# A change to a kernel

A Trainium2 kernel in Tile for eight cores. Each change is traced through the code before it is run; then its result is given, and at the end why.

## The inputs

From the reference program:

~~~python
D_MODEL = 1024
BATCH = 1
SEQ = 1024
DEPTH = 2
CHUNK = 64
Q_BLOCK = 2 * CHUNK
N_MIXERS = 2
CONV_WIDTH = 3
MIX_WIDTH = D_MODEL
SB_HEADS = 16
SB_HEAD_DIM = MIX_WIDTH // SB_HEADS
N_MEM = 256
MEM_HEADS = 4
MEM_HEAD_DIM = 128
MEM_WIDTH = MEM_HEADS * MEM_HEAD_DIM
IN_WIDTH = 3 * MIX_WIDTH + MEM_WIDTH
OUT_WIDTH = MIX_WIDTH + MEM_WIDTH
D_FF = -(-(8 * D_MODEL) // (3 * 256)) * 256
N_CONV_LAYERS = (DEPTH + N_MIXERS - 1) // N_MIXERS
EPS = 1e-6
kernel_name = "hybrid_shortconv_stickbreaking_memxattn"
_drawn_inputs = setup_float32
def setup_float32(seed: int = 0) -> dict:
    key = jax.random.key(0)
    ks = jax.random.split(key, 13)
    f32 = jnp.float32
    x = jax.random.normal(ks[0], (BATCH, SEQ, D_MODEL), f32)
    mem = jax.random.normal(ks[1], (BATCH, N_MEM, D_MODEL), f32)
    w_in = jax.random.normal(ks[2], (DEPTH, D_MODEL, IN_WIDTH), f32) * D_MODEL ** -0.5
    w_out = jax.random.normal(ks[3], (DEPTH, OUT_WIDTH, D_MODEL), f32) * OUT_WIDTH ** -0.5
    w_mem_kv = jax.random.normal(ks[4], (DEPTH, D_MODEL, 2 * MEM_WIDTH), f32) * D_MODEL ** -0.5
    w_conv = jax.random.normal(ks[5], (N_CONV_LAYERS, CONV_WIDTH, MIX_WIDTH), f32) * CONV_WIDTH ** -0.5
    w_ffn_in = jax.random.normal(ks[6], (DEPTH, D_MODEL, 2 * D_FF), f32) * D_MODEL ** -0.5
    w_ffn_out = jax.random.normal(ks[7], (DEPTH, D_FF, D_MODEL), f32) * D_FF ** -0.5
    g_mix = 1.0 + 0.02 * jax.random.normal(ks[8], (DEPTH, D_MODEL), f32)
    g_mem = 1.0 + 0.02 * jax.random.normal(ks[9], (DEPTH, D_MODEL), f32)
    g_ffn = 1.0 + 0.02 * jax.random.normal(ks[10], (DEPTH, D_MODEL), f32)
    g_q = 1.0 + 0.02 * jax.random.normal(ks[11], (DEPTH, MEM_HEAD_DIM), f32)
    g_k = 1.0 + 0.02 * jax.random.normal(ks[12], (DEPTH, MEM_HEAD_DIM), f32)
    return {"x": x, "mem": mem, "w_in": w_in, "w_out": w_out, "w_mem_kv": w_mem_kv,
            "w_conv": w_conv, "w_ffn_in": w_ffn_in, "w_ffn_out": w_ffn_out,
            "g_mix": g_mix, "g_mem": g_mem, "g_ffn": g_ffn, "g_q": g_q, "g_k": g_k}
def setup_float32(seed=0):
    import zlib
    import numpy as np
    out = dict(_drawn_inputs(seed))
    spreads = {}
    factors = {'g_mem': 8.0, 'g_ffn': 3.366, 'g_q': 8.0, 'g_k': 8.0}
    for name, (base, spread) in spreads.items():
        noise = np.random.default_rng([zlib.crc32(name.encode()), seed]).standard_normal(out[name].shape)
        drawn = base * np.exp(spread * noise) if base else spread * noise
        out[name] = __import__('jax').numpy.asarray(drawn.astype(out[name].dtype))
    for name, factor in factors.items():
        out[name] = (out[name] * factor).astype(out[name].dtype)
    return out
def setup_inputs():
    return {k: jnp.asarray(v).astype(jnp.bfloat16) for k, v in setup_float32(0).items()}
~~~

## The kernel

This version passes the check below. Parts that the changes do not touch are left out, as marked.

~~~python
from concourse import mybir
import concourse.bass as bass
BF = mybir.dt.bfloat16
F32 = mybir.dt.float32
I32 = mybir.dt.int32
AF = mybir.ActivationFunctionType
ALU = mybir.AluOpType
AX = mybir.AxisListType
ALL = ("core_a", "core_b", "hbm")
EPS = 1e-6
NEG = -1e30
def input_shard_spec():
# ... lines 13 to 17 left out
def kernel(tc, ins, outs):
    nc = tc.nc
    x, mem = ins["x"][0], ins["mem"][0]
    out = outs[0][0]
    pid = nc.partition_id()
    par = pid % 2
# ... lines 24 to 26 left out
    dv, ac, pe, gp, sp = nc.vector, nc.scalar, nc.tensor, nc.gpsimd, nc.sync
    with tc.sbuf_pool(name="wts", bufs=1) as wp, \
# ... lines 29 to 31 left out
        def acc(name="acc"):
            return pp.tile([128, 512], F32, name=name, tag="acc", bufs=5)
        def small(shape, dt, name="sm"):
            return pp.tile(shape, dt, name=name, tag="sm", bufs=3)
        xrt = ap.tile([128, 16, 512], BF, name="xrt")
        xr = [xrt[:, 8 * h:8 * h + 8, :] for h in range(2)]
        xv = xrt[:].rearrange("p a b -> p (a b)").rearrange("p (R k f) -> p R k f", R=8, k=8)
        x1 = [ap.tile([128, 8, 512], BF, name=f"x1{h}") for h in range(2)]
        hb = [[ap.tile([128, 8, 512], BF, name=f"hb{h}{t}") for t in range(3)] for h in range(2)]
        mx = [hb[h][0] for h in range(2)]
        mo = [hb[h][1][:].rearrange("p a b -> p (a b)").rearrange("p (t r f) -> p t r f", t=2, r=8) for h in range(2)]
        ssx = ap.tile([128, 8], F32, name="ssx")
        ssr = [[ap.tile([128, 8, 4], F32, name=f"ssr{h}{i}") for i in range(3)] for h in range(2)]
        def flat(t, lo, n):
            return t[:, lo:lo + n, :].rearrange("p a b -> p (a b)")
        identf = ap.tile([128, 128], F32, name="identf")
        ident = ap.tile([128, 128], BF, name="ident")
        negm = ap.tile([128, 128], BF, name="negm")
        ntri = ap.tile([128, 128], BF, name="ntri")
        nones = ap.tile([128, 128], BF, name="nones")
        onesb = ap.tile([128, 1], BF, name="onesb")
        c128 = ap.tile([128, 1], F32, name="c128")
        for t in (ident, identf):
            dv.memset(t[:], 0.0)
            gp.affine_select(t[:], t[:], pattern=[[-1, 128]], compare_op=ALU.not_equal, fill=1.0, base=0, channel_multiplier=1)
        dv.memset(negm[:], 0.0)
# ... lines 58 to 71 stand in the diff
        nsem = [0]
        def bcast(dst, src, pattern, mode="repeat"):
            s = cc.sems[nsem[0]]
# ... lines 75 to 92 stand in the diff
            raw = wk.tile([128, 8, 256], BF, name="kvraw", tag="kvraw", bufs=1)
            if after is not None:
                gate(raw, after)
            for s in range(2):
                sp.dma_start(
# ... lines 98 to 119 stand in the diff
                gate(t, after)
            sp.dma_start(out=t[:], in_=ins["w_out"][l].rearrange("(k p) n -> p k n", p=128))
            return t
        def load_f1(l, after=None):
            t = wp.tile([128, 8, 768], BF, name="wf1", tag="wf1")
            if after is not None:
                gate(t, after)
            for s in range(2):
                sp.dma_start(out=t[:, :, s * 256:(s + 1) * 256],
                             in_=ins["w_ffn_in"][l][:, bass.ds(pid * 256 + s * 2816, 256)].rearrange("(k p) n -> p k n", p=128))
            for s in range(2):
                sp.dma_start(out=t[:, :, 512 + s * 128:640 + s * 128],
                             in_=ins["w_ffn_in"][l][:, bass.ds(ch2 * 128 + s * 2816, 128)].rearrange("(k p) n -> p k n", p=128))
            return t
        def load_f2(l, after=None):
            t = wp.tile([128, 22, 128], BF, name="wf2", tag="wf2")
            if after is not None:
# ... lines 137 to 169 stand in the diff
            ps = acc("warm")
            for _ in range(n):
                pe.matmul(ps[:], wz[:, 0:128], wz[:], start=True, stop=True)
        warm(7)
# ... lines 174 to 180 stand in the diff
                pe.transpose(tp[:, k, :], memn[:, t, k * 128:(k + 1) * 128], ident[:])
            dv.tensor_copy(memT[:, :, t * 128:(t + 1) * 128], tp[:])
        def fold_tiles():
            return [wk.tile([128, 8, 256], BF, name=n, tag=n, bufs=1) for n in ("kvhi", "kvlo")]
        def fold_lo(l, raw, hi, lo, k):
            dv.scalar_tensor_tensor(lo[:, k, :], in0=raw[:, k, :], scalar=gmemf[:, l, k:k + 1], in1=hi[:, k, :], op0=ALU.mult, op1=ALU.subtract)
        def mem_kv(l, fold):
            vh = ap.tile([128, 2, 128], BF, name=f"vh{l}")
            vl = ap.tile([128, 2, 128], BF, name=f"vl{l}") if l == 0 else None
            khT = ap.tile([128, 256], F32, name=f"khT{l}")
# ... lines 191 to 217 stand in the diff
                dv.tensor_scalar(kn[:], pss[t][:, 0:128], rk[:, t:t + 1], None, op0=ALU.mult)
                kns.append(kn)
            yield
            for t in range(2):
                tp = small([128, 128], F32, "tpk")
                pe.transpose(tp[:], kns[t][:], identf[:])
                dv.tensor_scalar(khT[:, t * 128:(t + 1) * 128], tp[:], gqk[:, l:l + 1], None, op0=ALU.mult)
            yield
        xo = [ap.tile([128, 512], F32, name=f"xo{h}") for h in range(2)]
        xog = [ap.tile([128, 512], F32, name=f"xog{h}") for h in range(2)]
        def split_cols(cols):
            hl = wk.tile([128, 2, 4], BF, name="hl", tag="hl", bufs=2)
            dv.tensor_copy(hl[:, 0, :], cols[:, 0:4])
            dv.tensor_tensor(hl[:, 1, :], cols[:, 0:4], hl[:, 0, :], op=ALU.subtract)
            return hl
        def spread_hl(hl, name):
            ps = small([128, 512], F32, "spr")
            for t in range(4):
                for i in range(2):
                    pe.matmul(ps[:, t * 128:(t + 1) * 128], hl[:, i, t:t + 1].to_broadcast([128, 128]), ident[:],
                              start=i == 0, stop=i == 1)
            b = wk.tile([128, 512], F32, name=name, tag="rb", bufs=3)
            ac.copy(b[:], ps[:])
# ... lines 241 to 259 stand in the diff
            return [xq[:, k, :] for k in range(8)]
        def qproj(ws, xq):
            q = acc("q")
            n = 0
            for w in ws:
                for k in range(8):
# ... lines 266 to 271 stand in the diff
            sq = wk.tile([128, 256], F32, name="sqq", tag="sqq", bufs=1)
# ... lines 273 to 279 stand in the diff
                pe.matmul(mp[:, t:t + 1], sq[:, t * 128:(t + 1) * 128], c128[:], start=True, stop=True)
            s = small([128, 2, 256], F32, "sc")
            for t in range(2):
# ... lines 283 to 290 stand in the diff
            dv.scalar_tensor_tensor(nb[:], in0=mxs[:], scalar=-1.0, in1=rq[:], op0=ALU.mult, op1=ALU.mult)
            p32 = wk.tile([128, 2, 256], F32, name="p32", tag="p32", bufs=1)
            sm = wk.tile([128, 2], F32, name="sm", tag="smx", bufs=2)
            for t in range(2):
                ac.activation(p32[:, t, :], s[:, t, :], AF.Exp, bias=nb[:, t:t + 1], scale=rq[:, t:t + 1], accum_out=sm[:, t:t + 1])
            yield
            rs = wk.tile([128, 2], F32, name="rs", tag="rs", bufs=2)
            dv.reciprocal(rs[:], sm[:])
            pb = wk.tile([128, 2, 256], BF, name="pb", tag="pb", bufs=1)
            for t in range(2):
                dv.tensor_scalar(pb[:, t, :], p32[:, t, :], rs[:, t:t + 1], None, op0=ALU.mult)
            yield
            tp = small([128, 2, 256], BF, "tpp")
            for t in range(2):
                for j in range(2):
                    pe.transpose(tp[:, j, t * 128:(t + 1) * 128], pb[:, t, j * 128:(j + 1) * 128], ident[:])
            pT = wk.tile([128, 2, 256], BF, name="pT", tag="pT", bufs=1)
# ... lines 308 to 329 stand in the diff
                pe.matmul(ps[:], w[:, k, s * 128:(s + 1) * 128], rhs(h, k), start=k == 0, stop=k == 7)
            return ps
        def from_x0(h, k):
            return xv[:, 4 * h:4 * h + 4, k, :]
        def from_xr(h, k):
            return xr[h][:, k, :]
        def from_x1(h, k):
            return x1[h][:, k, :]
        def outproj(l, h, cell):
            ps = cell["ps"] = acc()
            nm = 2 if l == 0 else 1
            for k in range(8):
                pe.matmul(ps[:], wout[l][:, k, :], mx[h][:, k, :], start=k == 0, stop=False)
            yield
            for i in range(nm):
                for k in range(4):
                    pe.matmul(ps[:], wout[l][:, 8 + k, :], mo[h][:, i, 2 * k:2 * k + 2, :], start=False, stop=i == nm - 1 and k == 3)
            yield
        def residual(h, cell, gi, gnext, dst, i):
            ps = cell["ps"]
            snd = wk.tile([128, 512], BF, name="snd", tag="snd", bufs=2)
            dv.scalar_tensor_tensor(snd[:], in0=ps[:], scalar=gf[:, gi:gi + 1], in1=xog[h][:], op0=ALU.mult, op1=ALU.add)
            bcast(dst[h][:], snd[:], "R p f -> S p R f")
            dv.tensor_tensor(xo[h][:], ps[:], xo[h][:], op=ALU.add)
            sq = wk.tile([128, 512], BF, name="sq", tag="sq", bufs=2)
            ac.activation(sq[:], xo[h][:], AF.Square)
            if gnext is not None:
                ac.activation(xog[h][:], xo[h][:], AF.Copy, scale=gf[:, gnext:gnext + 1])
            yield
            mp = small([128, 4], F32, "ssp")
            for t in range(4):
                pe.matmul(mp[:, t:t + 1], sq[:, t * 128:(t + 1) * 128], onesb[:], start=True, stop=True)
            s4 = wk.tile([128, 4], F32, name="s4", tag="s4", bufs=2)
            dv.tensor_copy(s4[:], mp[:])
            bcast(ssr[h][i][:], s4[:], "R p f -> S p R f")
            yield
        rbs = {}
        def ffn_in(l, h, i):
            cols = [(0, 2), (1, 3), (4, 5)]
            for t in range(3):
# ... lines 370 to 374 left out
                rb = rbs[h]
                g1 = wk.tile([128, 512], F32, name="g1", tag="g1", bufs=2)
# ... lines 377 to 379 left out
                u1 = wk.tile([128, 512], F32, name="u1", tag="u1", bufs=2)
                dv.tensor_tensor(u1[:], u[:], rb[:], op=ALU.mult)
                hh = wk.tile([128, 512], BF, name="hh", tag="hh", bufs=3)
                dv.tensor_tensor(hh[:], s[:], u1[:], op=ALU.mult)
                bcast(hb[h][t][:], hh[:], "R p f -> S p R f")
                yield
        def ffn_out(l, h, cell, c0=0, c1=512):
            ps = cell["ps"] = acc()
            parts = [(2 * r + t, t, r) for t in range(2) for r in range(8)] + [(16 + r, 2, r) for r in range(6)]
            for n, (c, t, r) in enumerate(parts):
                if n in (8, 16):
                    yield
                pe.matmul(ps[:, 0:c1 - c0], wf2[l][:, c, :], hb[h][t][:, r, c0:c1], start=n == 0, stop=n == 21)
            yield
        def run(g, n=None):
            i = 0
            for _ in g:
                i += 1
                if i == n:
# ... lines 399 to 430 stand in the diff
            pe.transpose(tp[:, k, :], xown[:, k * 128:(k + 1) * 128], ident[:])
        dv.tensor_copy(xs[:, 0:4, :], tp[:, 0:4, :])
# ... lines 433 to 545 stand in the diff
        load_q(1, wq1[:])
        next(g_kv1)
        fa = ffn_in(0, 0, 0)
        next(fa)
        next(rbb)
        run(fa)
        wout.append(load_out(1, after=xo[1][:, 0:1]))
        fb = ffn_in(0, 1, 0)
# ... lines 554 to 560 stand in the diff
        run(fb)
        ob = ffn_out(0, 1, cb)
        qp = wk.tile([128, 2, 512], BF, name="qp", tag="kvhi", bufs=1)
        kTt = wk.tile([128, 2, 512], BF, name="kT", tag="kvlo", bufs=1)
        vvt = wk.tile([128, 2, 8, 128], BF, name="vv", tag="kvraw", bufs=1)
        gp.memset(vvt[:], 0.0)
        qT = [qp[:, h, :] for h in range(2)]
        kT = [kTt[:, h, :] for h in range(2)]
        vv = [vvt[:, a, :, :] for a in range(2)]
        def in1(h):
            qq = qproj([wq1], xq_copy(1, h))
            q = q_evac(qq)
            yield
            qs = proj(h, win1, 0, from_xr)
            m, r = recv_stats(h, 1)
            rb = spread(r, f"rb_1{h}")
            dv.scalar_tensor_tensor(qT[h], in0=qs[:], scalar=0.125, in1=rb[:], op0=ALU.mult, op1=ALU.mult)
            yield
            ks = proj(h, win1, 1, from_xr)
            dv.tensor_tensor(kT[h], ks[:], rb[:], op=ALU.mult)
            yield
            ma = memattn(1, h, q, m)
# ... lines 583 to 595 left out
        def attn(h):
# ... lines 597 to 602 left out
                extra = wk.tile([128, 4, 512], BF, name="extra", tag="extra", bufs=1)
# ... lines 604 to 639 left out
            for n, (a, j) in enumerate(units):
# ... lines 641 to 643 left out
                ps = pss[a]
                more = R[a, j] is not None
                pe.matmul(ps[:, lo[j]:512], ntri[:], spt[a, j][:, lo[j]:512], start=False, stop=not more)
                if more:
                    pe.matmul(ps[:, lo[j + 1]:512], nones[:], R[a, j][:, lo[j + 1]:512], start=False, stop=True)
                at = wk.tile([128, 512], BF, name="at", tag="at", bufs=3)
                ac.activation(at[:, lo[j]:512], ps[:, lo[j]:512], AF.Exp)
                pend.append((at, a, j))
                if n >= 2:
                    av(n - 2)
                if n % 2:
                    yield
            for n in (2 * nj - 2, 2 * nj - 1):
                av(n)
            mt = wk.tile([128, 512], BF, name="mt", tag="mt", bufs=2)
            dv.tensor_copy(mt[:], o[:])
            bcast(mx[h][:], mt[:], "R p f -> S p R f")
        next(ob)
        ia = in1(0)
# ... lines 663 to 669 stand in the diff
        run(at0, 2)
        next(ia)
        next(rbb)
        run(at0, 2)
        next(ma)
        next(ma)
# ... lines 676 to 681 left out
        mb, q = next(ib)
        wf1.append(load_f1(1, after=q[0][:, 0:1]))
        at1 = attn(1)
        run(at1, 2)
        next(ib)
        run(at1, 2)
        ca, cb = {}, {}
        oa = outproj(1, 0, ca)
# ... lines 690 to 696 stand in the diff
        run(at1, 2)
        next(mb)
        next(ra)
        run(at1)
# ... lines 701 to 707 stand in the diff
        run(fa)
        fb = ffn_in(1, 1, 2)
        run(fb, 4)
        tp = small([128, 4, 128], F32, "tpxo")
        for t in range(4):
            pe.transpose(tp[:, t, :], xo[1][:, t * 128:(t + 1) * 128], identf[:])
        xot = wk.tile([128, 4, 128], F32, name="xot", tag="rb", bufs=3)
        dv.tensor_copy(xot[:], tp[:])
        def send_out(h, t0, ft, nt):
            fin = flat(xr[h], 2 * t0, 2 * nt)
            bcast(fin.rearrange("p (t r f) -> p t r f", t=nt, r=8), ft[:], "R p t f -> S p t R f")
            r0 = h * 512 + t0 * 128
            sp.dma_start(out=out[r0:r0 + nt * 128, :].rearrange("(t p) f -> p t f", p=128),
                         in_=fin.rearrange("p (t f) -> p t f", t=nt))
        def final_tok(t0, nt):
            ps = [acc() for _ in range(nt)]
            parts = [(2 * r + t, t, r) for t in range(2) for r in range(8)] + [(16 + r, 2, r) for r in range(6)]
            def mm(i, lo, hi):
# ... lines 726 to 739 left out
        dv.tensor_tensor(xf[:], ca["ps"][:], xo[0][:], op=ALU.add)
        next(fb)
        tp = small([128, 4, 128], BF, "tpf")
# ... lines 743 to 755 left out
~~~

## The check

Each version is built for the chip and then run in the instruction-level simulator with its race detector on. The run must end, and the outputs must be finite and agree with the reference within bounds. A version can fail by a data race, a semaphore race, a deadlock, NaN or inf, wrong values, a read of memory that it has not written, or a refusal by the build. The simulator fills memory that was never written with NaN and refuses most reads of bytes that still belong to an earlier tile. Tile gives a tile its slot at its first write; tiles of one tag take their slots in the order in which the code first writes them, while other ready work may be reordered; a deadlock over slots is found when the kernel is built.

## Change 1, to the kernel above

~~~diff
--- before.py
+++ after.py
@@ -58,14 +58,21 @@
         gp.affine_select(negm[:], negm[:], pattern=[[1, 128]], compare_op=ALU.is_gt, fill=NEG, base=0, channel_multiplier=-1)
         dv.memset(nones[:], -1.0)
         gp.affine_select(ntri[:], nones[:], pattern=[[-1, 128]], compare_op=ALU.is_ge, fill=0.0, base=0, channel_multiplier=1)
-        dv.memset(onesb[:], 1.0)
+        dv.memset(onesb[:], 1.0 / 1024)
         dv.memset(c128[:], 1.0 / 128)
-        memx = wk.tile([128, 4, 512], BF, name="memx", tag="extra", bufs=1)
-        memn = flat(memx, 0, 4).rearrange("p (t d) -> p t d", t=2)
-        ac.dma_start(out=memn, in_=mem.rearrange("(t p) d -> p t d", p=128))
+        xown = flat(x1[0], 6, 2)
+        sp.dma_start(out=xown, in_=x[bass.ds(pid * 128, 128), :])
+        grow = ap.tile([34, 128], BF, name="grow")
+        ac.dma_start(out=grow[0:16, :], in_=ins["g_mem"].rearrange("l (k p) -> (l k) p", p=128))
+        ac.dma_start(out=grow[16:24, :], in_=ins["g_mix"][0].rearrange("(k p) -> k p", p=128))
+        ac.dma_start(out=grow[24:26, :], in_=ins["g_ffn"][:, bass.ds(pid * 128, 128)])
+        ac.dma_start(out=grow[26:27, :], in_=ins["g_mix"][1:2, bass.ds(pid * 128, 128)])
+        ac.dma_start(out=grow[27:29, :], in_=ins["g_q"][:, :])
+        ac.dma_start(out=grow[29:31, :], in_=ins["g_k"][:, :])
+        ac.dma_start(out=grow[31:34, :], in_=ins["w_conv"][0])
         shared = [xrt[:]] + [t[:] for t in x1 + hb[0] + hb[1] + ssr[0] + ssr[1] + [ssx]]
         NS = 40
-        msched = tc.manual_schedule(engines={mybir.EngineType.PE, mybir.EngineType.Activation, mybir.EngineType.DVE, mybir.EngineType.SP})
+        msched = tc.manual_schedule(engines={mybir.EngineType.PE, mybir.EngineType.Activation, mybir.EngineType.DVE, mybir.EngineType.SP, mybir.EngineType.Pool})
         msched.__enter__()
         cctx = tc.collective(replica_groups=[list(range(8))], shared_outs=shared, sems=NS)
         cc = cctx.__enter__()
@@ -75,18 +82,6 @@
             nsem[0] += 1
             inc = cc.remote_dma_broadcast_einops(dst, src, remote_sem=s, **{mode: pattern})
             cc.wait_inc(s, inc, acquire=[dst])
-        gmix0 = ap.tile([128, 8], BF, name="gmix0")
-        gmemb = ap.tile([128, 2, 8], BF, name="gmemb")
-        gown = ap.tile([128, 8], BF, name="gown")
-        wcv = ap.tile([128, 3], BF, name="wcv")
-        with nc.allow_non_contiguous_dma(reason="small per-feature vectors"):
-            ac.dma_start(out=gmemb[:], in_=ins["g_mem"].rearrange("l (k p) -> p l k", p=128))
-            ac.dma_start(out=gmix0[:], in_=ins["g_mix"][0].rearrange("(k p) -> p k", p=128))
-            for i, src in enumerate((ins["g_ffn"][0, bass.ds(pid * 128, 128)], ins["g_mix"][1, bass.ds(pid * 128, 128)],
-                                     ins["g_ffn"][1, bass.ds(pid * 128, 128)], ins["g_q"][0], ins["g_k"][0],
-                                     ins["g_q"][1], ins["g_k"][1])):
-                gp.dma_start(out=gown[:, i:i + 1], in_=src.unsqueeze(1))
-            gp.dma_start(out=wcv[:], in_=ins["w_conv"][0].rearrange("t c -> c t"))
         def gate(t, src):
             dv.tensor_copy(t[:, 0, 0:1], src)
         def load_kv(l, after=None):
@@ -98,22 +93,18 @@
                     out=raw[:, :, s * 128:(s + 1) * 128],
                     in_=ins["w_mem_kv"][l][:, bass.ds(head * 128 + s * 512, 128)].rearrange("(k p) n -> p k n", p=128))
             return raw
-        xown = flat(x1[0], 6, 2)
-        sp.dma_start(out=xown, in_=x[bass.ds(pid * 128, 128), :])
-        kvraw0 = load_kv(0)
         def load_q(l, t):
             sp.dma_start(out=t, in_=ins["w_in"][l][:, bass.ds(head * 128 + 3072, 128)].rearrange("(k p) n -> p k n", p=128))
-        wq0r = flat(x1[1], 0, 2).rearrange("p (k n) -> p k n", k=8)
-        load_q(0, wq0r)
+        def load_in_part(l, t, s):
+            sp.dma_start(out=t[:, :, s * 128:(s + 1) * 128],
+                         in_=ins["w_in"][l][:, bass.ds(pid * 128 + s * 1024, 128)].rearrange("(k p) n -> p k n", p=128))
         def load_in(l, after=None):
             t = wp.tile([128, 8, 384], BF, name=f"win{l}")
             if after is not None:
                 gate(t, after)
             for s in range(3):
-                sp.dma_start(out=t[:, :, s * 128:(s + 1) * 128],
-                             in_=ins["w_in"][l][:, bass.ds(pid * 128 + s * 1024, 128)].rearrange("(k p) n -> p k n", p=128))
+                load_in_part(l, t, s)
             return t
-        win0 = load_in(0)
         def load_out(l, after=None):
             t = wp.tile([128, 12, 128], BF, name=f"wout{l}")
             if after is not None:
@@ -137,33 +128,16 @@
                 gate(t, after)
             sp.dma_start(out=t[:], in_=ins["w_ffn_out"][l].rearrange("(k p) n -> p k n", p=128))
             return t
-        wout = [load_out(0)]
-        kvraw1 = load_kv(1)
-        wf1 = [load_f1(0)]
-        wf2 = [load_f2(0)]
-        def rsqrt_ops(t, n, name, steps=3):
-            y = wk.tile([128, 8], F32, name="nw_y", tag="nw_y", bufs=4)
-            a = wk.tile([128, 8], F32, name="nw_a", tag="nw_a", bufs=4)
-            i = wk.tile([128, 8], I32, name="nw_i", tag="nw_i", bufs=4)
+        def rsqrt(t, shift, n, name):
             r = ap.tile([128, n], F32, name=name)
-            ops = [lambda: dv.tensor_scalar(i[:, :n], t.bitcast(I32), 1, None, op0=ALU.logical_shift_right),
-                   lambda: dv.tensor_scalar(y[:, :n].bitcast(I32), i[:, :n], -1.0, float(0x5F3759DF), op0=ALU.mult, op1=ALU.add)]
-            for s in range(steps):
-                dst = r[:, :] if s == steps - 1 else y[:, :n]
-                ops += [lambda: dv.scalar_tensor_tensor(a[:, :n], in0=y[:, :n], scalar=-0.5, in1=y[:, :n], op0=ALU.mult, op1=ALU.mult),
-                        lambda: dv.tensor_tensor(a[:, :n], a[:, :n], t, op=ALU.mult),
-                        lambda dst=dst: dv.scalar_tensor_tensor(dst, in0=a[:, :n], scalar=1.5, in1=y[:, :n], op0=ALU.add, op1=ALU.mult)]
-            return r, ops
+            gp.tensor_scalar(r[:], t, shift, -0.5, op0=ALU.add, op1=ALU.pow)
+            return r
         def weave(*lists):
             lists = [list(x) for x in lists]
             while any(lists):
                 for x in lists:
                     if x:
                         x.pop(0)()
-        def rsqrt(t, n, name, steps=3):
-            r, ops = rsqrt_ops(t, n, name, steps)
-            weave(ops)
-            return r
         wz = wk.tile([128, 512], BF, name="wz", tag="mt", bufs=2)
         dv.memset(wz[:], 0.0)
         def warm(n):
@@ -174,7 +148,6 @@
         memT = ap.tile([128, 8, 256], BF, name="memT")
         mmean = ap.tile([128, 2], F32, name="mmean")
         kvs = {}
-        fills = {}
         def mem_T(t):
             tp = small([128, 8, 128], BF, "tpm")
             for k in range(8):
@@ -191,27 +164,30 @@
             ks = ap.tile([128, 2], F32, name=f"ks{l}")
             kvs[l] = (khT, vh, vl)
             pss = []
-            mm = [small([128, 256], F32, "kvps") for t in range(2)]
+            kps = acc("kvps")
+            mm = [kps[:, t * 256:(t + 1) * 256] for t in range(2)]
             for i, w in enumerate(fold):
-                for t in range(2):
-                    for k in range(8):
-                        pe.matmul(mm[t][:], memT[:, k, t * 128:(t + 1) * 128], w[:, k, :], start=i == 0 and k == 0, stop=i == 1 and k == 7)
+                for k in range(8):
+                    for t in range(2):
+                        pe.matmul(mm[t], memT[:, k, t * 128:(t + 1) * 128], w[:, k, :], start=i == 0 and k == 0 and t == 0, stop=i == 1 and k == 7)
+                if i == 0:
+                    yield
             yield
             for t in range(2):
                 ps = mm[t]
                 kv = wk.tile([128, 256], F32, name="kvf", tag="kvf", bufs=2)
-                ac.copy(kv[:], ps[:])
+                ac.copy(kv[:], ps)
                 junk = wk.tile([128, 128], F32, name="junk2", tag="junk2", bufs=2)
-                ac.activation(junk[:], kv[:, 0:128], AF.Square, accum_out=ks[:, t:t + 1])
+                ac.activation(junk[:], kv[:, 0:128], AF.Square, scale=128 ** -0.5, accum_out=ks[:, t:t + 1])
                 dv.tensor_scalar(vh[:, t, :], kv[:, 128:256], mrstd[:, t:t + 1], None, op0=ALU.mult)
                 if l == 0:
                     dv.scalar_tensor_tensor(vl[:, t, :], in0=kv[:, 128:256], scalar=mrstd[:, t:t + 1], in1=vh[:, t, :],
                                             op0=ALU.mult, op1=ALU.subtract)
                 pss.append(kv)
             yield
-            dv.scalar_tensor_tensor(ks[:], in0=ks[:], scalar=1.0 / 128, in1=meps[:], op0=ALU.mult, op1=ALU.add)
-            rk, ops = rsqrt_ops(ks[:], 2, f"rk{l}")
-            weave(ops, *fills.pop(("kv", l), []))
+            rk = ap.tile([128, 2], F32, name=f"rk{l}")
+            for t in range(2):
+                gp.tensor_scalar(rk[:, t:t + 1], ks[:, t:t + 1], meps[:, t:t + 1], -0.5, op0=ALU.add, op1=ALU.pow)
             kns = []
             for t in range(2):
                 kn = wk.tile([128, 128], F32, name="kn", tag="kn", bufs=2)
@@ -241,19 +217,17 @@
             return b
         def spread(cols, name):
             return spread_hl(split_cols(cols), name)
-        def stats(ss, name):
-            n = 8 if name == "x" else 4
-            m = ap.tile([128, n], F32, name="m_" + name)
-            dv.tensor_scalar(m[:], ss, 1.0 / 1024, EPS, op0=ALU.mult, op1=ALU.add)
-            return m, rsqrt(m[:], n, "r_" + name, steps=2)
         def recv_stats(h, i):
             ss = wk.tile([128, 4], F32, name="ss4", tag="ss4", bufs=2)
             dv.tensor_reduce(ss[:], ssr[h][i][:].rearrange("p r t -> p t r"), axis=AX.X, op=ALU.add)
-            return stats(ss[:], f"{i}{h}")
+            r = rsqrt(ss[:], EPS, 4, f"r_{i}{h}")
+            m = ap.tile([128, 4], F32, name=f"m_{i}{h}")
+            dv.tensor_scalar(m[:], ss[:], EPS, None, op0=ALU.add)
+            return m, r
         def xq_copy(l, h):
             if l == 0:
-                xq = wk.tile([128, 2, 8, 128], BF, name="xq", tag="xq", bufs=1)
-                dv.tensor_copy(xq[:], xv[:, bass.ds(par * 2 + 4 * h, 2), :, :])
+                xq = flat(hb[h][2], 0, 4).rearrange("p (t k f) -> p t k f", t=2, k=8)
+                gp.tensor_copy(xq, xv[:, bass.ds(par * 2 + 4 * h, 2), :, :])
                 return [xq[:, :, k, :] for k in range(8)]
             xq = wk.tile([128, 8, 256], BF, name="xq", tag="xq", bufs=1)
             dv.tensor_copy(xq[:], xr[h][:, :, bass.ds(par * 256, 256)])
@@ -266,6 +240,11 @@
                     pe.matmul(q[:, 0:256], w[:, k, :], xq[k], start=n == 0, stop=n == 8 * len(ws) - 1)
                     n += 1
             return q
+        def q_evac0(q, qf, sq, h):
+            c = slice(256 * h, 256 * h + 256)
+            ac.copy(qf[:, c], q[:, 0:256])
+            ac.activation(sq[:, c], q[:, 0:256], AF.Square)
+            return qf[:, c], sq[:, c]
         def q_evac(q):
             qf = wk.tile([128, 256], F32, name="qf", tag="qf", bufs=1)
             ac.copy(qf[:], q[:, 0:256])
@@ -273,7 +252,7 @@
             ac.activation(sq[:], q[:, 0:256], AF.Square)
             return qf, sq
         def memattn(l, h, qq, m):
-            khT, vh, vl = kvs[l]
+            khT, vh, _ = kvs[l]
             qf, sq = qq
             mp = small([128, 2], F32, "mp")
             for t in range(2):
@@ -283,8 +262,7 @@
                 pe.matmul(s[:, t, :], qf[:, t * 128:(t + 1) * 128], khT[:], start=True, stop=True)
             tt = wk.tile([128, 2], F32, name="tt", tag="tt", bufs=2)
             dv.scalar_tensor_tensor(tt[:], in0=m[:, bass.ds(par * 2, 2)], scalar=EPS, in1=mp[:], op0=ALU.mult, op1=ALU.add)
-            rq, ops = rsqrt_ops(tt[:], 2, f"rq{l}{h}")
-            weave(ops, *fills.pop(("q", l, h), []))
+            rq = rsqrt(tt[:], 0.0, 2, f"rq{l}{h}")
             mxs = wk.tile([128, 2], F32, name="mxs", tag="mxs", bufs=2)
             dv.reduce_max(mxs[:], s[:], axis=AX.X)
             nb = wk.tile([128, 2], F32, name="nb", tag="nb", bufs=2)
@@ -308,22 +286,68 @@
             dv.tensor_copy(pT[:], tp[:])
             yield
             o = small([128, 256], F32, "o")
-            vs = [vh, vl] if vl is not None else [vh]
-            n = 0
-            for v in vs:
-                for j in range(2):
-                    pe.matmul(o[:], v[:, j, :], pT[:, j, :], start=n == 0, stop=n == 2 * len(vs) - 1)
-                    n += 1
-            if l == 0:
+            for j in range(2):
+                pe.matmul(o[:], vh[:, j, :], pT[:, j, :], start=j == 0, stop=j == 1)
+            ms = wk.tile([128, 256], BF, name="ms1", tag="ms", bufs=2)
+            ac.copy(ms[:], o[:])
+            bcast(mo[h][:, 0], ms[:], "R p f -> S p R f")
+            yield
+        def memattn0(q, m):
+            khT, vh, vl = kvs[0]
+            mp = small([128, 4], F32, "mp")
+            s = []
+            for h in range(2):
+                qf, sq = q[h]
+                for t in range(2):
+                    pe.matmul(mp[:, 2 * h + t:2 * h + t + 1], sq[:, t * 128:(t + 1) * 128], c128[:], start=True, stop=True)
+            tt = wk.tile([128, 4], F32, name="tt0", tag="tt0", bufs=1)
+            mxs = wk.tile([128, 4], F32, name="mxs0", tag="mxs0", bufs=1)
+            nb = wk.tile([128, 4], F32, name="nb0", tag="nb0", bufs=1)
+            sm = wk.tile([128, 4], F32, name="sm0", tag="sm0", bufs=1)
+            rs = wk.tile([128, 4], F32, name="rs0", tag="rs0", bufs=1)
+            for h in range(2):
+                dv.scalar_tensor_tensor(tt[:, 2 * h:2 * h + 2], in0=m[:, bass.ds(par * 2 + 4 * h, 2)], scalar=EPS,
+                                        in1=mp[:, 2 * h:2 * h + 2], op0=ALU.mult, op1=ALU.add)
+            rq = rsqrt(tt[:], 0.0, 4, "rq0")
+            for h in range(2):
+                sc = small([128, 2, 256], F32, "sc")
+                s.append(sc)
+                for t in range(2):
+                    pe.matmul(sc[:, t, :], q[h][0][:, t * 128:(t + 1) * 128], khT[:], start=True, stop=True)
+                dv.reduce_max(mxs[:, 2 * h:2 * h + 2], sc[:], axis=AX.X)
+            yield
+            dv.scalar_tensor_tensor(nb[:], in0=mxs[:], scalar=-1.0, in1=rq[:], op0=ALU.mult, op1=ALU.mult)
+            p32 = [wk.tile([128, 2, 256], F32, name="p320", tag="g1", bufs=2) for h in range(2)]
+            for h in range(2):
+                for t in range(2):
+                    c = slice(2 * h + t, 2 * h + t + 1)
+                    ac.activation(p32[h][:, t, :], s[h][:, t, :], AF.Exp, bias=nb[:, c], scale=rq[:, c], accum_out=sm[:, c])
+            yield
+            pb = [wk.tile([128, 2, 256], BF, name="pb0", tag="hh", bufs=3) for h in range(2)]
+            for h in range(2):
+                dv.reciprocal(rs[:, 2 * h:2 * h + 2], sm[:, 2 * h:2 * h + 2])
+                for t in range(2):
+                    dv.tensor_scalar(pb[h][:, t, :], p32[h][:, t, :], rs[:, 2 * h + t:2 * h + t + 1], None, op0=ALU.mult)
+            yield
+            for h in range(2):
+                tp = small([128, 2, 256], BF, "tpp")
+                for t in range(2):
+                    for j in range(2):
+                        pe.transpose(tp[:, j, t * 128:(t + 1) * 128], pb[h][:, t, j * 128:(j + 1) * 128], ident[:])
+                pT = wk.tile([128, 2, 256], BF, name="pT0", tag="snd", bufs=2)
+                dv.tensor_copy(pT[:], tp[:])
+                yield
+                o = small([128, 256], F32, "o")
+                n = 0
+                for v in (vh, vl):
+                    for j in range(2):
+                        pe.matmul(o[:], v[:, j, :], pT[:, j, :], start=n == 0, stop=n == 3)
+                        n += 1
                 ms = wk.tile([128, 2, 256], BF, name="ms0", tag="ms", bufs=2)
                 ac.copy(ms[:, 0, :], o[:])
                 dv.tensor_tensor(ms[:, 1, :], o[:], ms[:, 0, :], op=ALU.subtract)
                 bcast(mo[h], ms[:], "R p t f -> S p t R f")
-            else:
-                ms = wk.tile([128, 256], BF, name="ms1", tag="ms", bufs=2)
-                ac.copy(ms[:], o[:])
-                bcast(mo[h][:, 0], ms[:], "R p f -> S p R f")
-            yield
+                yield
         def proj(h, w, s, rhs):
             ps = acc()
             for k in range(8):
@@ -399,32 +423,9 @@
                     return
         halo = ap.tile([128, 2, 2], F32, name="halo")
         dv.memset(halo[:, 0, :], 0.0)
-        raws = []
-        def conv_a(h, rb, p0, p1):
-            rb2, b, t1 = [flat(x1[h], 2 * i, 2).bitcast(F32) for i in range(3)]
-            ops = [lambda: dv.tensor_tensor(rb2, rb[:], rb[:], op=ALU.mult),
-                   lambda: dv.tensor_tensor(b, p0[:], rb[:], op=ALU.mult),
-                   lambda: dv.tensor_tensor(t1, p1[:], rb2, op=ALU.mult)]
-            return (b, t1, rb2), ops
-        def conv_b(h, bt, p2):
-            b, t1, _ = bt
-            y = wk.tile([128, 514], F32, name="y", tag="y", bufs=1)
-            dv.tensor_copy(y[:, 0:2], halo[:, h, :])
-            dv.tensor_tensor(y[:, 2:514], p2[:], t1, op=ALU.mult)
-            if h == 0:
-                dv.tensor_copy(halo[:, 1, :], y[:, 512:514])
-            c = flat(x1[h], 6, 2).bitcast(F32)
-            ac.activation(c, y[:, 2:514], AF.Copy, scale=wcf[:, 2:3])
-            mt = wk.tile([128, 512], BF, name="mt", tag="mt", bufs=2)
-            def finish():
-                dv.tensor_tensor(mt[:], c, b, op=ALU.mult)
-                bcast(mx[h][:], mt[:], "R p f -> S p R f")
-            def keep():
-                dv.tensor_copy(xo[h][:].rearrange("p (t f) -> p t f", t=4).unsqueeze(2), xv[:, 4 * h:4 * h + 4, bass.ds(pid, 1), :])
-                ac.activation(xog[h][:], xo[h][:], AF.Copy, scale=gf[:, 0:1])
-            return [lambda: dv.scalar_tensor_tensor(c, in0=y[:, 1:513], scalar=wcf[:, 1:2], in1=c, op0=ALU.mult, op1=ALU.add),
-                    lambda: dv.scalar_tensor_tensor(c, in0=y[:, 0:512], scalar=wcf[:, 0:1], in1=c, op0=ALU.mult, op1=ALU.add),
-                    finish, keep]
+        win0 = wp.tile([128, 8, 384], BF, name="win0")
+        for i in range(2):
+            load_in_part(0, win0, i)
         xs = flat(x1[0], 4, 2).rearrange("p (k f) -> p k f", k=8)
         tp = small([128, 8, 128], BF, "tpx")
         for k in range(8):
@@ -433,113 +434,163 @@
         ac.copy(xs[:, 4:8, :], tp[:, 4:8, :])
         for i in range(2):
             bcast(xv[:, :, 4 * i:4 * i + 4, :], xs[:, 4 * i:4 * i + 4, :], "R p k f -> S p R k f")
+        gate(win0[:, :, 256:384], xs[:, 4, 0:1])
+        load_in_part(0, win0, 2)
         sx = wk.tile([128, 1], F32, name="sx", tag="s4", bufs=2)
-        ac.activation(flat(x1[1], 2, 2), xown, AF.Square, accum_out=sx[:])
+        ac.activation(flat(x1[1], 2, 2), xown, AF.Square, scale=1.0 / 32, accum_out=sx[:])
         bcast(ssx[:].unsqueeze(2), sx[:], "R p f -> S p R f")
-        gmemf = ap.tile([128, 2, 8], F32, name="gmemf")
-        dv.tensor_copy(gmemf[:], gmemb[:])
-        gmixf = ap.tile([128, 8], F32, name="gmixf")
-        dv.tensor_copy(gmixf[:], gmix0[:])
+        memx = wk.tile([128, 4, 512], BF, name="memx", tag="extra", bufs=1)
+        memn = flat(memx, 0, 4).rearrange("p (t d) -> p t d", t=2)
+        sp.dma_start(out=memn, in_=mem.rearrange("(t p) d -> p t d", p=128))
+        kvraw0 = load_kv(0)
+        wq0r = flat(x1[1], 0, 2).rearrange("p (k n) -> p k n", k=8)
+        load_q(0, wq0r)
+        wout = [load_out(0)]
+        kvraw1 = load_kv(1)
+        wf1 = [load_f1(0)]
+        wf2 = [load_f2(0)]
+        tp = small([128, 34], BF, "tpg")
+        pe.transpose(tp[:], grow[:], ident[0:34, 0:34])
+        gall = ap.tile([128, 34], F32, name="gall")
+        dv.tensor_copy(gall[:], tp[:])
+        gmemf = gall[:, 0:16].rearrange("p (l k) -> p l k", l=2)
+        gmixf, gf, wcf = gall[:, 16:24], gall[:, 24:27], gall[:, 31:34]
+        warm(10)
+        for k in range(8):
+            dv.tensor_scalar(win0[:, k, 0:256], win0[:, k, 0:256], gmixf[:, k:k + 1], None, op0=ALU.mult)
+        for k in range(8):
+            ac.activation(win0[:, k, 256:384], win0[:, k, 256:384], AF.Copy, scale=gmixf[:, k:k + 1])
+        gqk = ap.tile([128, 2], F32, name="gqk")
+        dv.scalar_tensor_tensor(gqk[:], in0=gall[:, 27:29], scalar=128 ** -0.5, in1=gall[:, 29:31], op0=ALU.mult, op1=ALU.mult)
+        P = {}
+        def pj(h, s, i):
+            if i == 0:
+                P[h, s] = acc()
+            for k in range(4 * i, 4 * i + 4):
+                pe.matmul(P[h, s][:], win0[:, k, s * 128:(s + 1) * 128], from_x0(h, k), start=k == 0, stop=k == 7)
+        for h, i in ((0, 0), (0, 1), (1, 0), (1, 1), (0, 2)):
+            pj(h, i, 0)
+        pj(0, 0, 1)
+        pj(0, 1, 1)
+        pj(0, 2, 1)
+        rall = rsqrt(ssx[:], EPS, 8, "r_x")
+        mall = ap.tile([128, 8], F32, name="m_x")
+        gp.tensor_scalar(mall[:], ssx[:], EPS, None, op0=ALU.add)
+        xq = [xq_copy(0, h) for h in range(2)]
+        hl = [split_cols(rall[:, 4 * h:4 * h + 4]) for h in range(2)]
+        def spread0(h):
+            ps = small([128, 512], F32, "spr")
+            for t in range(4):
+                for i in range(2):
+                    pe.matmul(ps[:, t * 128:(t + 1) * 128], hl[h][:, i, t:t + 1].to_broadcast([128, 128]), ident[:],
+                              start=i == 0, stop=i == 1)
+            rb2, rb = [flat(x1[h], 2 * i, 2).bitcast(F32) for i in range(2)]
+            ac.copy(rb, ps[:])
+            ac.activation(rb2, ps[:], AF.Square)
+            return rb, rb2
+        conv = {}
+        def conv_a(h, r):
+            rb, rb2 = r
+            b = flat(x1[h], 4, 2).bitcast(F32)
+            t1 = rb2
+            dv.tensor_tensor(t1, P[h, 1][:], rb2, op=ALU.mult)
+            y = wk.tile([128, 514], F32, name="y", tag="y", bufs=1)
+            dv.tensor_copy(y[:, 0:2], halo[:, h, :])
+            dv.tensor_tensor(y[:, 2:514], P[h, 2][:], t1, op=ALU.mult)
+            if h == 0:
+                dv.tensor_copy(halo[:, 1, :], y[:, 512:514])
+            dv.tensor_tensor(b, P[h, 0][:], rb, op=ALU.mult)
+            c = flat(x1[h], 6, 2).bitcast(F32)
+            ac.activation(c, y[:, 2:514], AF.Copy, scale=wcf[:, 2:3])
+            conv[h] = (y, b, c)
+        def conv_b(h):
+            y, b, c = conv[h]
+            dv.scalar_tensor_tensor(c, in0=y[:, 1:513], scalar=wcf[:, 1:2], in1=c, op0=ALU.mult, op1=ALU.add)
+            dv.scalar_tensor_tensor(c, in0=y[:, 0:512], scalar=wcf[:, 0:1], in1=c, op0=ALU.mult, op1=ALU.add)
+            mt = wk.tile([128, 512], BF, name="mt", tag="mt", bufs=2)
+            dv.tensor_tensor(mt[:], c, b, op=ALU.mult)
+            bcast(mx[h][:], mt[:], "R p f -> S p R f")
+        def keep(h):
+            dv.tensor_copy(xo[h][:].rearrange("p (t f) -> p t f", t=4).unsqueeze(2), xv[:, 4 * h:4 * h + 4, bass.ds(pid, 1), :])
+            ac.activation(xog[h][:], xo[h][:], AF.Copy, scale=gf[:, 0:1])
+        r0 = spread0(0)
+        pj(1, 0, 1)
+        pj(1, 1, 1)
         mem_T(0)
         mem_T(1)
-        warm(4)
         hi0, lo0 = fold_tiles()
+        conv_a(0, r0)
+        pj(1, 2, 0)
+        pj(1, 2, 1)
+        r1 = spread0(1)
         for k in range(0, 8, 2):
             ac.activation(hi0[:, k, :], kvraw0[:, k, :], AF.Copy, scale=gmemf[:, 0, k:k + 1])
         for k in range(1, 8, 2):
             dv.tensor_scalar(hi0[:, k, :], kvraw0[:, k, :], gmemf[:, 0, k:k + 1], None, op0=ALU.mult)
+        for k in (1, 3, 5, 7):
+            fold_lo(0, kvraw0, hi0, lo0, k)
+        conv_b(0)
+        for k in (0, 2, 4, 6):
+            fold_lo(0, kvraw0, hi0, lo0, k)
         for t in range(2):
             junk = flat(x1[1], 4 + 2 * t, 2)
-            ac.activation(junk, memn[:, t, :], AF.Square, accum_out=mmean[:, t:t + 1])
+            ac.activation(junk, memn[:, t, :], AF.Square, scale=1.0 / 32, accum_out=mmean[:, t:t + 1])
+        mrstd = rsqrt(mmean[:], EPS, 2, "mrstd")
+        meps = ap.tile([128, 2], F32, name="meps")
+        gp.tensor_scalar(meps[:], mmean[:], EPS, EPS, op0=ALU.add, op1=ALU.mult)
         g_kv0 = mem_kv(0, (hi0, lo0))
-        meps = ap.tile([128, 2], F32, name="meps")
-        mrstd, mops = rsqrt_ops(mmean[:], 2, "mrstd")
-        for k in (1, 3, 5, 7):
-            fold_lo(0, kvraw0, hi0, lo0, k)
-        weave([lambda: dv.tensor_scalar(mmean[:], mmean[:], 1.0 / 1024, EPS, op0=ALU.mult, op1=ALU.add)] + mops,
-              [lambda k=k: fold_lo(0, kvraw0, hi0, lo0, k) for k in (0, 2, 4, 6)])
-        dv.tensor_scalar(meps[:], mmean[:], EPS, None, op0=ALU.mult)
+        next(g_kv0)
         next(g_kv0)
         wq0 = [wp.tile([128, 8, 128], BF, name=f"wq0{i}") for i in range(2)]
         for k in range(8):
             g = gmixf[:, k:k + 1]
             ac.activation(wq0[0][:, k, :], wq0r[:, k, :], AF.Copy, scale=g)
             dv.scalar_tensor_tensor(wq0[1][:, k, :], in0=wq0r[:, k, :], scalar=g, in1=wq0[0][:, k, :], op0=ALU.mult, op1=ALU.subtract)
-        xqa = xq_copy(0, 0)
-        q = qproj(wq0, xqa)
-        for k in range(8):
-            g = gmixf[:, k:k + 1]
-            dv.tensor_scalar(win0[:, k, 0:256], win0[:, k, 0:256], g, None, op0=ALU.mult)
-            gp.tensor_scalar(win0[:, k, 256:384], win0[:, k, 256:384], g, None, op0=ALU.mult)
-        gf = ap.tile([128, 8], F32, name="gf")
-        dv.tensor_copy(gf[:, 0:7], gown[:, 0:7])
-        wcf = ap.tile([128, 3], F32, name="wcf")
-        dv.tensor_copy(wcf[:], wcv[:])
-        gqk = ap.tile([128, 2], F32, name="gqk")
-        for l in range(2):
-            dv.scalar_tensor_tensor(gqk[:, l:l + 1], in0=gf[:, 3 + 2 * l:4 + 2 * l], scalar=128 ** -0.5,
-                                    in1=gf[:, 4 + 2 * l:5 + 2 * l], op0=ALU.mult, op1=ALU.mult)
         next(g_kv0)
-        q = q_evac(q)
-        p0 = proj(0, win0, 0, from_x0)
-        p1 = proj(0, win0, 1, from_x0)
-        mall = ap.tile([128, 8], F32, name="m_x")
-        rall, rops = rsqrt_ops(mall[:], 8, "r_x", steps=2)
-        mop = lambda: dv.tensor_scalar(mall[:], ssx[:], 1.0 / 1024, EPS, op0=ALU.mult, op1=ALU.add)
-        fills["kv", 0] = [[mop] + rops]
+        qf = wk.tile([128, 512], F32, name="qf0", tag="u1", bufs=2)
+        sq = wk.tile([128, 512], F32, name="sq0", tag="u1", bufs=2)
+        qs = []
+        q0 = qproj(wq0, xq[0])
+        qs.append(q_evac0(q0, qf, sq, 0))
+        q1 = qproj(wq0, xq[1])
+        conv_a(1, r1)
         next(g_kv0)
-        hl0 = split_cols(rall[:, 0:4])
-        hl1 = split_cols(rall[:, 4:8])
         next(g_kv0)
-        rb0 = spread_hl(hl0, "rb_x0")
-        ma = memattn(0, 0, q, mall[:, 0:4])
-        bt0, ops = conv_a(0, rb0, p0, p1)
-        xqs = []
-        fills["q", 0, 0] = [[lambda: xqs.append(xq_copy(0, 1))] + ops]
+        qs.append(q_evac0(q1, qf, sq, 1))
         hi1, lo1 = fold_tiles()
+        ma = memattn0(qs, mall)
+        next(ma)
+        conv_b(1)
         for k in range(8):
             ac.activation(hi1[:, k, :], kvraw1[:, k, :], AF.Copy, scale=gmemf[:, 1, k:k + 1])
-        next(ma)
-        p2 = proj(0, win0, 2, from_x0)
-        rest = conv_b(0, bt0, p2)
-        q = qproj(wq0, xqs[0])
-        next(ma)
-        weave(rest)
-        q = q_evac(q)
-        p0 = proj(1, win0, 0, from_x0)
-        next(ma)
-        for k in range(0, 4):
-            fold_lo(1, kvraw1, hi1, lo1, k)
-        rb1 = spread_hl(hl1, "rb_x1")
-        next(ma)
-        mb = memattn(0, 1, q, mall[:, 4:8])
-        bt1, ops = conv_a(1, rb1, p0, None)
-        fills["q", 0, 1] = [ops[:2] + [lambda k=k: fold_lo(1, kvraw1, hi1, lo1, k) for k in range(4, 8)]]
-        next(mb)
-        p1 = proj(1, win0, 1, from_x0)
-        next(mb)
-        dv.tensor_tensor(bt1[1], p1[:], bt1[2], op=ALU.mult)
-        p2 = proj(1, win0, 2, from_x0)
-        weave(conv_b(1, bt1, p2))
         ca, cb = {}, {}
         oa, ob = outproj(0, 0, ca), outproj(0, 1, cb)
         next(oa)
-        next(mb)
-        next(mb)
+        next(ma)
+        for h in range(2):
+            keep(h)
+        next(ma)
+        g_kv1 = mem_kv(1, (hi1, lo1))
+        next(g_kv1)
+        next(ma)
+        for k in range(8):
+            fold_lo(1, kvraw1, hi1, lo1, k)
+        next(ma)
+        next(ma)
+        next(ma)
+        next(ob)
+        next(g_kv1)
         msched.__exit__(None, None, None)
         msched = tc.manual_schedule(engines={mybir.EngineType.PE, mybir.EngineType.SP})
         msched.__enter__()
         next(oa)
-        ra = residual(0, ca, 0, 1, x1, 0)
+        ra = residual(0, ca, 0, 2, x1, 0)
         next(ra)
-        g_kv1 = mem_kv(1, (hi1, lo1))
-        next(g_kv1)
         next(g_kv1)
         next(g_kv1)
         next(ra)
         next(ob)
-        next(ob)
-        rbb = residual(1, cb, 0, 1, x1, 0)
+        rbb = residual(1, cb, 0, 2, x1, 0)
         next(rbb)
         win1 = load_in(1, after=xo[1][:, 0:1])
         wq1 = wp.tile([128, 8, 128], BF, name="wq1")
@@ -554,7 +605,7 @@
         run(fb, 3)
         ca, cb = {}, {}
         run(ffn_out(0, 0, ca))
-        ra = residual(0, ca, 1, 2, xr, 1)
+        ra = residual(0, ca, 2, 1, xr, 1)
         next(ra)
         next(fb)
         next(ra)
@@ -663,7 +714,7 @@
         run(ia, 3)
         next(ob)
         next(ob)
-        rbb = residual(1, cb, 1, 2, xr, 1)
+        rbb = residual(1, cb, 2, 1, xr, 1)
         next(rbb)
         ma, _ = next(ia)
         at0 = attn(0)
@@ -690,7 +741,7 @@
         next(oa)
         run(at1, 2)
         next(oa)
-        ra = residual(0, ca, 2, None, x1, 2)
+        ra = residual(0, ca, 1, None, x1, 2)
         next(ra)
         wf2.append(load_f2(1, after=xo[0][:, 0:1]))
         next(mb)
@@ -701,7 +752,7 @@
         fa = ffn_in(1, 0, 2)
         run(fa, 3)
         run(outproj(1, 1, cb))
-        rbb = residual(1, cb, 2, None, x1, 2)
+        rbb = residual(1, cb, 1, None, x1, 2)
         next(rbb)
         next(fa)
         next(rbb)
~~~

### Trace

1. The hunks, in the diff's order.
- Constants and first loads: `onesb` becomes 1/1024. `xown` (x1[0] rows 6:8) loads first. The gains and `w_conv` go into a 34-row `grow`. Pool joins the manual schedule.
- `gmix0`, `gmemb`, `gown` and `wcv` go. `load_in_part` arrives. The `wout`, `kvraw1`, `wf1` and `wf2` loads move later.
- `rsqrt` becomes one Pool op, add then pow.
- `mem_kv` puts both token halves in one `acc` bank and gains a yield.
- `xq` for layer 0 moves into hb[h][2].
- `memattn0` handles both halves in layer 0, with scratch in tags g1, hh, snd and u1.
- The layer-0 main sequence is rewritten: `pj`, `spread0`, `conv_a`, `conv_b` and `keep`, with x1 rows as scratch.
- The `gi`/`gnext` indices of `residual` change.

2. Gains. `grow` rows are 0:16 g_mem, 16:24 g_mix[0], 24:26 g_ffn, 26 g_mix[1], 27:29 g_q, 29:31 g_k, 31:34 w_conv. This covers all 34 rows before `pe.transpose(tp[:], grow[:], ident[0:34, 0:34])`. `gf` is therefore (ffn0, ffn1, mix1). The calls `residual(0, ca, 0, 2, ...)`, `(…, 2, 1, …)` and `(…, 1, None, …)` send ffn0 then mix1 then ffn1, which is the right order. `gqk` multiplies columns 27:29 by 29:31, pairing g_q[l] with g_k[l].

3. Scales. `onesb` at 1/1024 is exact in bf16. `sx` squares x/32, so the sum is a mean. `recv_stats` adds EPS both for r and for m. `ks` squares with scale 128^-0.5, and rk = (ks + meps)^-0.5 with meps = (mean + EPS)·EPS. The formulas match the old ones. All Pool operands (`ssx`, `ss`, `tt`, `ks`, `meps`, `mmean`, `xv` among them) are SBUF, so the PSUM ban on GpSimd is not met.

4. The shared bank in `mem_kv`. Does the t=1 group lose its start? The first matmul is i=0, k=0, t=0 with `start` true. The Trainium skill's PSUM page says that clears the whole 2 KiB bank's bits. At t=1, k=0 the bits on columns 256:512 are clear, so that matmul overwrites; k=1 to 7 and i=1 accumulate. No later `start` reaches the bank. The sums are right.

5. Generator counts. `mem_kv` yields 5 times. `g_kv0` is advanced 2, then 1, then 2, making 5. `g_kv1` is advanced 2 inside the manual schedule, 2 after `residual`, and once after `load_q(1, wq1[:])`, making 5. Its first advance reads only `hi1`; `fold_lo(1, ...)` precedes the second, which reads `lo1`. `memattn0` yields 3 + 2·2 = 7 times and is advanced 7 times, so both `mo` broadcasts are emitted.

6. `acc` slots, 5 in all. P[0,0], P[0,1], P[1,0], P[1,1] and P[0,2] fill five. P[1,2] is written after `conv_a(0, r0)` has issued the reads of the three P[0,*]. Then P[1,*], `kps` and `q0` make five. `q1` needs a release, and `ac.copy(kv[:], ps)` for `kps` is issued earlier by the third `next(g_kv0)`. No wait cycle appears. In `memattn0`, `mp` and two `sc` take the three `sm` slots, and `tpp` takes the one freed by `tt`.

7. SP order. `load_kv(1)` waits for `kvraw0`, whose last readers are `fold_lo(0, ...)`. Those readers need memory and gain loads queued earlier, and through DVE order `conv_a(0)`, hence the xv and ssx broadcasts emitted earlier. The later SP loads, `wf1` and `wf2`, feed none of them. This closes.

8. `xq` in hb[h][2]. A peer writes that tile only from `ffn_in` t=2, after it has received this core's x1 from `residual`, which follows both `qproj` calls on PE. This closes.

9. x1[0] scratch. `xown` is in rows 6:8 and `xs` in 4:6. `spread0(0)` writes rows 0:2 (`rb2`) and 2:4 (`rb`); `conv_a(0)` writes `b` at 4:6 and `c` at 6:8, after the transposes of `xown`, its square and the `xs` sends. Nothing still needed is lost.

10. x1[1] scratch. What lives in rows 0:2? `wq0r = flat(x1[1], 0, 2).rearrange("p (k n) -> p k n", k=8)`, filled by `load_q(0, wq0r)`: 2·512 = 1024 bf16, or 8·128, 2048 bytes per partition. The square of `xown` goes to rows 2:4 and the memory junk to 4:6 and 6:8, so those miss it. `spread0(1)` forms `rb2, rb = [flat(x1[h], 2 * i, 2).bitcast(F32) for i in range(2)]`: with i=0, `rb2` is rows 0:2, 512 fp32, the same 2048 bytes.

11. Is `wq0r` read before that write? `r1 = spread0(1)` stands before the `hi0` folds and issues `ac.activation(rb2, ps[:], AF.Square)` on ACT. The loop `ac.activation(wq0[0][:, k, :], wq0r[:, k, :], AF.Copy, scale=g)` comes only after both `next(g_kv0)`. ACT is in the manual schedule, and the Trainium skill's engine page calls its queue strict FIFO; DVE's reads of `wq0r` also follow in program order. No reload of `wq0r` lies between. The old code built `wq0` before `conv_a(1, ...)` wrote those rows, so the order has been reversed. The accesses are on one tile and ordered, so this is no race, and the bytes are written, so no unwritten read.

12. The value read. Every bf16 pair in `wq0r` is now the halves of an fp32 r² for a token. The even elements are low mantissa halves, close to random bits. `rb` is a sum of two bf16 parts, so its square fills the 24-bit mantissa. A random bf16 has an all-ones exponent with chance 1/256. Over 512 tokens about two are expected, giving inf or NaN in `wq0[0]`, and inf − inf in `wq0[1]`. A poisoned weight column makes one row of `qf` non-finite for all tokens, `mp` sums over it with `c128`, and the softmax and `mo` follow.

13. Without an all-ones exponent, about a quarter of the low halves exceed 1e19 in size. `q_evac0` squares q, which overflows fp32 to inf, so `tt` is inf. Non-finite values therefore arise on nearly any draw; otherwise the queries are still wrong.

14. Weighing: the overwritten `wq0r` is certain on every schedule, since program order fixes it. The other places closed. The forecast is NaN or inf from the layer-0 queries, with finite wrong values as the smaller alternative.

Verdict before the run: it produces NaN or inf (chance of passing: 3 in 100).

### Result

The version was refused by the build.

~~~text
AssertionError: tensor_scalar on nc.gpsimd: op0=add and op1=pow must each be one of bypass, add, subtract, mult, max, min, is_equal, is_gt, is_ge, is_le, is_lt, the Pool engine's TENSOR_SCALAR op set (neuron-cc: NCC_IXCG966 "Instruction engine check failed (Pool)"; a bit-vector op pair is a Vector-engine-only form there, NCC_IBIR766). not_equal and the bit-vector ops run on nc.vector.tensor_scalar; divide, pow, mod and abs_max on neither engine's tensor_scalar
~~~

## Trying a fix

The message says that Pool's `tensor_scalar` cannot take op0=add with op1=pow, and that neither engine's form has pow. The change's new body of `rsqrt` issues that pair, and so does the `rk` loop in `mem_kv`. A repair must supply (t + shift)^-0.5 from legal instructions. Moving the call to DVE would not. The old shift-and-subtract seed with three Newton steps does, inside the new one-call `rsqrt`; `rk` can use it on `ks` plus `meps`. Pool's add and mult for `mall` and `meps` stay. Steps 10 to 12 also hold: `spread0(1)` overwrites `wq0r` in x1[1] rows 0:2 before `wq0` is built. That call must follow the `wq0` loop and still precede `conv_a(1, r1)`; no new buffer is needed.

~~~diff
--- before.py
+++ after.py
@@ -131,5 +131,12 @@
         def rsqrt(t, shift, n, name):
             r = ap.tile([128, n], F32, name=name)
-            gp.tensor_scalar(r[:], t, shift, -0.5, op0=ALU.add, op1=ALU.pow)
+            a = wk.tile([128, 8], F32, name="nw_a", tag="nw_a", bufs=2)
+            dv.tensor_scalar(r[:], t, shift, None, op0=ALU.add)
+            dv.tensor_scalar(r[:].bitcast(I32), r[:].bitcast(I32), 1, None, op0=ALU.logical_shift_right)
+            dv.tensor_scalar(r[:].bitcast(I32), r[:].bitcast(I32), -1.0, float(0x5F3759DF), op0=ALU.mult, op1=ALU.add)
+            for _ in range(3):
+                dv.scalar_tensor_tensor(a[:, :n], in0=r[:], scalar=-0.5, in1=r[:], op0=ALU.mult, op1=ALU.mult)
+                dv.scalar_tensor_tensor(a[:, :n], in0=t, scalar=shift, in1=a[:, :n], op0=ALU.add, op1=ALU.mult)
+                dv.scalar_tensor_tensor(r[:], in0=a[:, :n], scalar=1.5, in1=r[:], op0=ALU.add, op1=ALU.mult)
             return r
         def weave(*lists):
@@ -186,7 +193,6 @@
                 pss.append(kv)
             yield
-            rk = ap.tile([128, 2], F32, name=f"rk{l}")
-            for t in range(2):
-                gp.tensor_scalar(rk[:, t:t + 1], ks[:, t:t + 1], meps[:, t:t + 1], -0.5, op0=ALU.add, op1=ALU.pow)
+            dv.tensor_tensor(ks[:], ks[:], meps[:], op=ALU.add)
+            rk = rsqrt(ks[:], 0.0, 2, f"rk{l}")
             kns = []
             for t in range(2):
@@ -523,5 +529,4 @@
         pj(1, 2, 0)
         pj(1, 2, 1)
-        r1 = spread0(1)
         for k in range(0, 8, 2):
             ac.activation(hi0[:, k, :], kvraw0[:, k, :], AF.Copy, scale=gmemf[:, 0, k:k + 1])
@@ -548,4 +553,5 @@
             dv.scalar_tensor_tensor(wq0[1][:, k, :], in0=wq0r[:, k, :], scalar=g, in1=wq0[0][:, k, :], op0=ALU.mult, op1=ALU.subtract)
         next(g_kv0)
+        r1 = spread0(1)
         qf = wk.tile([128, 512], F32, name="qf0", tag="u1", bufs=2)
         sq = wk.tile([128, 512], F32, name="sq0", tag="u1", bufs=2)
~~~

No `pow` is left in the printed code, and every operation of the seed and the Newton steps was used on DVE before. With `spread0(1)` after the `wq0` loop and the third `next(g_kv0)`, `wq0r` is read first and `conv_a(1, r1)` still finds its input. The scratch adds two 32-byte slots; `hl[1]` lives longer. The remaining risk is a fault that the early refusal hid, in space, slots or remote ordering, which weighs more than the patch itself. Chance of passing: 66 in 100.

The patched version stopped with an error in the simulator.

~~~text
concourse.bass_interp.WorkerFailure: Worker process crashed during simulation: 1 (exit code 1), 2 (exit code 1), 3 (exit code 1), 4 (exit code 1), 5 (exit code 1), 6 (exit code 1), 7 (exit code 1), 8 (exit code 1)
Worker 1 raised RuntimeError: I-453: start=False matmul into kvps_421 outside an open accumulation group in that PSUM bank (none started, already stopped, or the data belongs to another group): missing start=True?
(The other workers' errors are in this exception's `raised`, and on stderr.)
~~~

### A second try, on top of the first

The refusal by the build is gone: the first patch cured it, and the run reaches another fault that it hid. The new message names `kvps`, the bank in which `mem_kv` interleaves two token halves, and a start=False matmul outside an open group. Only t=0 gets `start`; t=1 at i=0, k=0 adds into columns 256:512 without a start of its own. At i=1, k=7 the t=0 matmul also stops while t=1 has one matmul left. Step 4 weighed only the written-bits. A second start in that bank would clear the first half's bits before its k=1 matmul. Each half therefore gets its own bank and its own start, which keeps the interleaving and the new yield.

~~~diff
--- before.py
+++ after.py
@@ -172,10 +172,10 @@
             kvs[l] = (khT, vh, vl)
             pss = []
-            kps = acc("kvps")
-            mm = [kps[:, t * 256:(t + 1) * 256] for t in range(2)]
+            kps = [acc("kvps") for t in range(2)]
+            mm = [kps[t][:, 0:256] for t in range(2)]
             for i, w in enumerate(fold):
                 for k in range(8):
                     for t in range(2):
-                        pe.matmul(mm[t], memT[:, k, t * 128:(t + 1) * 128], w[:, k, :], start=i == 0 and k == 0 and t == 0, stop=i == 1 and k == 7)
+                        pe.matmul(mm[t], memT[:, k, t * 128:(t + 1) * 128], w[:, k, :], start=i == 0 and k == 0, stop=i == 1 and k == 7)
                 if i == 0:
                     yield
~~~

Each group now opens and closes alone in its bank. The risk is the `acc` count: three P[1,*] and two `kvps` fill all five slots. `q0` and `q1` then take the two `kvps` slots, whose copies the third `next(g_kv0)` issues earlier. For layer 1 the two stand beside the two `outproj` tiles, four in all. Values and remote ordering have not yet been shown by a complete run, so a further hidden fault weighs most. Chance of passing: 70 in 100.

The patched version passed the check.

The pass confirms that all three repairs work together; none was tested alone, nor was the patched version run on a chip. The `pow` fault is cured by legal instructions. Given up are the inverse roots on Pool, which DVE now computes by twelve instructions a call, and the one-bank layout of `mem_kv`. The simulator's message for `kvps` lists several alternatives. The second try says that the t=1 matmul at i=0, k=0 adds into columns 256:512; as step 4 has it, the bits there are clear and that matmul overwrites.

## Why change 1 failed

The deciding rule comes from the message alone: an op must belong to the op set of the instruction on its engine, and pow is in neither engine's `tensor_scalar`. The assertion fires as the instruction is built, so the first such call reached ends the build; by the printed order that is likely `rall = rsqrt(ssx[:], EPS, 8, "r_x")`. Before the change, the inverse roots were a shift, a subtraction from a constant and Newton steps on `dv`.

The second rule comes from the simulator's message. For the simulator's group check, a start=False matmul needs an accumulation group that is open in its bank. The two `small` tiles, each with its own start, met this before. By the written-bits of the Trainium skill's PSUM page, step 4's sums hold on the shared bank, so for `mem_kv` the separate banks only satisfy the check and leave the sums as they were.

On a chip. The build refuses this version, so no program exists and nothing reaches a chip.

The trace in hindsight. Step 14's "The other places closed" is wrong, because step 3 left out the op set. Step 3 examined these lines, checked only that the Pool operands lie in SBUF and that the formulas agree, and closed. It assumed that an ALU op legal somewhere is legal in this instruction on this engine. No printed line of the kernel before the change uses `ALU.pow`; that made pow a new op to be questioned.

Step 4 computed the sums rightly from the written-bits but did not ask whether the simulator would accept both groups in one bank. The first try's run refused a start=False matmul into `kvps`.

Steps 10 to 12 found that `spread0(1)` writes `rb2` over `wq0r` before `wq0` is formed. By the printed order that holds. The first patch moved the call before anything ran, so no run shows whether NaN or finite wrong values would have come of it. The verdict of NaN or inf is therefore untested, and the actual result was a refusal.

To carry over. When a change moves arithmetic into a new engine, instruction and op combination, check the op itself against that instruction's op set on that engine, besides its memory and its formula. When it packs two accumulations into one PSUM bank, check the group rule of the checker as well as the written-bits.
